# A change to a kernel

A Trainium2 kernel in raw Bass. Each change is traced through the code before it is run; then its result is given, and at the end why.

## The inputs

From the reference program:

~~~python
D_MODEL = 1024
BATCH = 1
SEQ = 1024
DEPTH = 1
DEC_BATCH = 1
DEC_SEQ = 32
PAST_LEN = 128
CHUNK = 64
PLE_DIM = 256
MIX_WIDTH = D_MODEL
CONV_CH = MIX_WIDTH // 2
POOL_CH = MIX_WIDTH - CONV_CH
CONV_K = 31
POOL_WINDOWS = (2, 4, 8, 16)
N_POOL_GROUPS = len(POOL_WINDOWS)
POOL_GROUP = POOL_CH // N_POOL_GROUPS
POOL_HIST = max(POOL_WINDOWS) - 1
IN_COLS = 2 * CONV_CH + POOL_CH
N_EXPERT_GROUPS = 4
EXPERTS_PER_GROUP = 8
N_EXPERTS = N_EXPERT_GROUPS * EXPERTS_PER_GROUP
TOP_K = 2
D_EXPERT = D_MODEL // 2
DISPATCH_BLOCK = 128
EPS = 1e-6
kernel_name = "hybrid_conv_pool_hmoe_stream_step"
~~~

The reference program's inputs, by name, type and shape:

~~~text
x_prompt: float32 [1, 1024, 1024]
x_sample: float32 [1, 32, 1024]
state_conv: float32 [1, 1, 30, 512]
state_pool: float32 [1, 1, 15, 512]
p_prompt: float32 [1, 1, 1024, 256]
p_sample: float32 [1, 1, 32, 256]
g_mix: float32 [1, 1024]
w_in: float32 [1, 1024, 1536]
w_dw: float32 [1, 31, 512]
b_dw: float32 [1, 512]
g_conv_ln: float32 [1, 512]
b_conv_ln: float32 [1, 512]
w_pw: float32 [1, 512, 512]
b_pw: float32 [1, 512]
w_pool: float32 [1, 4, 128, 128]
pool_scale: float32 [1, 512]
w_out: float32 [1, 1024, 1024]
g_ffn: float32 [1, 1024]
w_route_group: float32 [1, 1024, 4]
b_route_group: float32 [1, 4]
w_route_expert: float32 [1, 1024, 32]
b_route_expert: float32 [1, 32]
w_exp_gate: float32 [1, 32, 1024, 512]
w_exp_up: float32 [1, 32, 1024, 512]
w_exp_down: float32 [1, 32, 512, 1024]
g_ple: float32 [1, 1024]
w_ple_gate: float32 [1, 1024, 1024]
b_ple_gate: float32 [1, 1024]
w_ple_proj: float32 [1, 256, 1024]
g_final: float32 [1024]
~~~

## The kernel

This version passes the check below. Parts that the changes do not touch are left out, as marked.

~~~python
from contextlib import ExitStack
import concourse.bass as bass
from concourse import mybir
F32, F32R = mybir.dt.float32, mybir.dt.float32r
BF16, I32 = mybir.dt.bfloat16, mybir.dt.int32
ACT, ALU, AX = mybir.ActivationFunctionType, mybir.AluOpType, mybir.AxisListType
P = 128
D, SEQ, DEC, CH = 1024, 1024, 32, 512
PLE, TAPS, POOL_HIST, POOL_GROUPS = 256, 31, 15, 4
CONV_HIST = TAPS - 1
GROUPS, PER_GROUP, D_EXP = 4, 8, 512
EXPERTS = GROUPS * PER_GROUP
EPS = 1e-6
KD = D // P
KE = D_EXP // P
KC = CH // P
GAP = 32
# ... lines 18 to 27 left out
P_ALL = P_PHIST + POOL_HIST
BLOCK, SIDES = 64, P // 64
MAX_BLOCKS = (SEQ + DEC + BLOCK - 1) // BLOCK
MAX_EXTRA = 2 * (SEQ + DEC) // BLOCK
ITEMS = EXPERTS + MAX_EXTRA
# ... lines 33 to 35 left out
LATE = 5
# ... lines 37 to 41 left out
PIECES = GU + DOWN
LANDED = (32, 32, 32, 32, 16, 16)
def load_piece(eng, S, s, n, slot, e):
    if type(n) is not int or n >= 1:
        eng.wait_ge(S.raw_loaded[s], n * LANDED[s])
    if type(n) is not int:
        eng.sem_inc(S.waits_met, 1)
    if type(n) is not int or n >= 2:
        eng.wait_ge(S.w_ready[s], n - 1)
    if type(n) is not int:
        eng.sem_inc(S.waits_met, 1)
    raw = S.raw[:, slot, s, :]
    if s in GU:
        rows = slice(2 * P * s, 2 * P * s + 2 * P)
        for m in range(2):
            eng.dma_start(raw.rearrange("p (k m n) -> p k m n", k=2, m=2)[:, :, m, :],
                          S.w_experts[m][0, e, rows, :].rearrange("o (k p) n -> p (o k) n", p=P)).then_inc(S.raw_loaded[s], 16)
# ... lines 59 to 63 left out
def copy_piece(eng, S, n, s, items, on_act=None):
# ... lines 65 to 67 left out
    raw = S.raw[:, n % 2, s, :] if type(n) is int else S.raw[:, bass.ds(n % 2, 1), s, :]
    copy = eng.copy if on_act or (on_act is None and s in (0, 2, 4)) else eng.tensor_copy
    copy(S.work[s][:, :], raw).then_inc(S.w_ready[s], 1)
def gather_tokens(pool, S, i):
    if type(i) is int and i == 0:
        ids = S.item_tokens[:, 0:1]
    else:
        ids = S.ids[:, :]
        pool.tensor_copy(ids, S.item_tokens[:, bass.ds(i, 1)]).then_inc(S.ids_ready, 1)
        pool.wait_ge(S.ids_ready, i)
        pool.sem_inc(S.waits_met, 1)
    pool.indirect_dma_start(out=S.x_tokens[:, :], out_offset=None,
                            in_=S.h2_rows.rearrange("t (h n) -> (t h) n", h=SIDES),
# ... lines 81 to 93 stand in the diff
class Shared:
    pass
PARTS = ("g", "a", "u")
PART_AT = {"a": 0, "g": CH, "u": 2 * CH}
KH = KD // 2
HALF = D // 2
BATCHES = tuple((t,) for t in range(TILES))
DEEP = 6
GROUP_TILES = ((0,), (1, 2), (3, 4), (5, 6), (7, 8))
GROUPS_A = 3
PARTED = len(GROUP_TILES)
# ... lines 105 to 113 left out
def next_tap(count, of):
    for v, n in enumerate(of):
# ... lines 116 to 118 left out
def front(nc, S, i):
# ... lines 120 to 127 left out
    with ExitStack() as ctx:
        sb = lambda n, s, d=F32, at=ctx: at.enter_context(nc.sbuf_tensor(n, s, d))
        sem = lambda n: S.stack.enter_context(nc.semaphore(n))
        mean_of = sb("mean_of_channels", [P, P])
        gain = sb("g_mix_rows", [P, D])
# ... lines 133 to 136 left out
        with ExitStack() as over:
            S.p_rows, S.proj_w = sb("p_rows", [P, TILES, PLE], F32, over), sb("ple_proj", [P, PLE // P, D], F32, over)
# ... lines 139 to 141 left out
        with ExitStack() as first:
# ... lines 143 to 152 left out
            rows = sb("param_rows", [P_ALL, CH], F32, first)
            tail = sb("state_tail", [P, KC, 90], F32, first)
        wo_hi = sb("w_out_hi", [P, KD, D], F32R)
        with ExitStack() as at_lo:
            wo_raw1 = sb("w_out_raw", [P, KD, D], F32, at_lo)[:, :, half(1)]
        wo_lo = sb("w_out_lo", [P, KD, D], F32R)
# ... lines 159 to 167 left out
        x2 = [sb(f"x2_tile{j}", [P, D]) for j in range(3)]
        h2 = [sb(f"h2_tile{j}", [P, D]) for j in range(2)]
        gain2 = gain
        x, xn = S.room[0:DEEP], S.room[DEEP:2 * DEEP]
        conv, pooled, w_pw, w_pool, state_rows = S.conv, S.pooled, S.w_pw, S.w_pool, S.state_rows
        bank = [ctx.enter_context(nc.psum_tensor(f"bank{b}", [P, 512], F32)) for b in range(5)]
        taps_bank = ctx.enter_context(nc.psum_tensor("taps_bank", [P, 1024], F32))
# ... lines 175 to 178 left out
        x_loaded = [sem(f"x_loaded{j}") for j in range(3)]
        gain_loaded, par_loaded, const_set = sem("gain_loaded"), sem("par_loaded"), sem("const_set")
        squared, mean_ready, rstd_ready = S.squared[0], S.mean_ready[0], S.rstd_ready[0]
        norm_ready, turned, hi_ready, lo_ready = sem("norm_ready"), S.turned, S.hi_ready, S.lo_ready
        side_turned, side_left = sem("side_turned"), sem("side_left")
        w_loaded, w_hi_ready, w_split, z_ready = (
            {s: sem(f"{n}_{s}") for s in PARTS} for n in ("w_in_loaded", "w_in_hi_ready", "w_in_split", "z_ready"))
        inv_step = sem("inv_step")
        sig_ready, a_ready, a_whole, tail_read = S.sig_ready, sem("a_ready"), sem("a_whole"), sem("tail_read")
        conv_step, conv_done = sem("conv_step"), sem("conv_done")
        product_ready, product_added, taps_left = sem("product_ready"), sem("product_added"), sem("taps_left")
        u_left, u_whole, window_step, pool_done = sem("u_left"), sem("u_whole"), sem("window_step"), sem("pool_done")
        wo_loaded, wo_hi_ready, wo_split = [sem(f"w_out_loaded{h}") for h in range(2)], sem("w_out_hi_ready"), sem("w_out_split")
        mean_sum, centred, sq_ready, var_sum = sem("mean_sum"), sem("centred"), sem("sq_ready"), sem("var_sum")
        var_ready, ln_ready, diag_ready, bc_ready, scaled = (sem(n) for n in (
            "var_ready", "ln_rstd_ready", "diag_ready", "rstd_broadcast", "scaled"))
        c_ready, o_ready, o_hi_ready, o_left = sem("c_ready"), sem("o_product"), sem("o_hi_ready"), sem("o_left")
        out_ready, added, x2_loaded = sem("out_product"), sem("added"), S.x2_loaded
        row_loaded = sem("row_loaded")
        squared2, mean2, rstd2_ready, h2_ready = S.squared[1], S.mean_ready[1], S.rstd_ready[1], sem("h2_ready")
# ... lines 199 to 205 stand in the diff
                    if t >= DEEP:
                        sp.wait_ge(norm_ready, t - DEEP + 1)
                    if t >= 3:
                        sp.wait_ge(x_loaded[t % 3], 16 * (t // 3))
                    if t < TILES - 1:
                        sp.dma_start(x[t % DEEP], x_prompt[0, t * P:(t + 1) * P, :]).then_inc(x_loaded[t % 3], 16)
                    else:
                        sp.dma_start(x[t % DEEP][GAP:GAP + DEC, :], x_sample[0]).then_inc(x_loaded[t % 3], 16)
                def load_w(c, s):
                    if c > 0:
# ... lines 216 to 220 left out
                sp.dma_start(gain[:, :], i["g_mix"][0].partition_broadcast(P)).then_inc(gain_loaded, 16)
# ... lines 222 to 227 left out
                for at, part in ((0, i["w_dw"][0]), (P_BDW, i["b_dw"]), (P_GLN, i["g_conv_ln"]), (P_BLN, i["b_conv_ln"]),
                                 (P_BPW, i["b_pw"]), (P_SCALE, i["pool_scale"]), (P_CHIST, i["state_conv"][0, 0]),
                                 (P_PHIST, i["state_pool"][0, 0])):
                    sp.dma_start(rows[at:at + part.shape[0], :], part).then_inc(par_loaded, 16)
# ... lines 232 to 243 left out
                with sp.Fori(EXPERTS * BLOCK // P, ITEMS * BLOCK // P) as e:
                    sp.dma_start(S.y_rows[bass.ds(e * P, P), :].rearrange("p (j n) -> p j n", n=P),
                                 S.zero[:, :].unsqueeze(1).to_broadcast([P, KD, P])).then_inc(S.y_cleared, 16)
                rest = ITEMS * BLOCK % P
                sp.dma_start(S.y_rows[ITEMS * BLOCK - rest:ITEMS * BLOCK, :].rearrange("p (j n) -> p j n", n=P),
# ... lines 249 to 252 left out
                sp.dma_start(gain2[:, :], i["g_ffn"][0].partition_broadcast(P)).then_inc(row_loaded, 16)
                sp.dma_start(S.route_bias[:, 0:GROUPS], i["b_route_group"][0].partition_broadcast(P)).then_inc(row_loaded, 16)
                sp.dma_start(S.route_bias[:, GROUPS:], i["b_route_expert"][0].partition_broadcast(P)).then_inc(row_loaded, 16)
# ... lines 256 to 310 left out
            @block.gpsimd
# ... lines 312 to 391 left out
            @block.scalar
# ... lines 393 to 717 left out
            @block.vector
            def _(dve):
                def mean(t):
                    dve.wait_ge(squared, t + 1)
                    dve.tensor_scalar(ms[:, t:t + 1], ss[:, t:t + 1], 1.0 / D, EPS, ALU.mult, ALU.add).then_inc(mean_ready, 1)
# ... lines 723 to 748 left out
                def taps(count):
                    for _ in range(count):
# ... lines 751 to 754 left out
                        src, w = a_ext[c][:, cols.start + k:cols.stop + k], S.par[:, c, k:k + 1]
                        base = STEPS_BEFORE[v]
                        if k == 0:
# ... lines 758 to 763 left out
                            dve.tensor_scalar(acc, src, w, S.par[:, c, P_BDW:P_BDW + 1], ALU.mult, ALU.add).then_inc(conv_step, 1)
                        else:
                            dve.wait_ge(conv_step, base + k)
                            last = k == VEC_TAPS[v] - 1
                            dve.scalar_tensor_tensor(conv[:, c, cols] if last else acc, src, w, acc, ALU.mult, ALU.add)\
# ... lines 769 to 771 left out
                def window(c, e):
# ... lines 773 to 776 left out
                    src = u_ext if e == 0 else sums[(e - 1) % 2]
                    if e <= c:
                        d = 1 << e
                        first = 2 * d - 1
                        dve.tensor_tensor(sums[e % 2][:, first:], src[:, first:], src[:, first - d:U_PAD + COLS - d], ALU.add)\
# ... lines 782 to 784 left out
                    dve.tensor_tensor(src[:, U_PAD:U_PAD + 16], src[:, U_PAD:U_PAD + 16], inv[:, c, :], ALU.mult)\
# ... lines 786 to 788 left out
                    dve.scalar_tensor_tensor(pooled[:, c, :], src[:, U_PAD:], 1.0 / (2 << c), u_ext[:, U_PAD:],
# ... lines 790 to 800 left out
                def variance(m):
                    dve.wait_ge(var_sum, m + 1)
                    for j, t in enumerate(GROUP_TILES[m]):
                        n = rows_of[t]
                        dve.tensor_scalar(ln_var[0:n, t:t + 1], var_bank[0:n, j:j + 1], EPS, None, ALU.add).then_inc(var_ready, 1)
                def diagonals(m):
# ... lines 807 to 809 left out
                    for j, t in enumerate(GROUP_TILES[m]):
# ... lines 811 to 834 left out
                def mean_square(t):
                    dve.wait_ge(squared2, t + 1)
                    dve.tensor_scalar(ms2[:, t:t + 1], ss2[:, t:t + 1], 1.0 / D, EPS, ALU.mult, ALU.add).then_inc(mean2, 1)
# ... lines 838 to 1075 left out
            @block.tensor
            def _(pe):
# ... lines 1078 to 1112 left out
                def par_turn():
                    pe.wait_ge(par_loaded, 8 * 16)
                    for c in range(KC):
                        last = pe.transpose(taps_bank[:, c * P_ALL:(c + 1) * P_ALL], rows[:, c * P:(c + 1) * P], S.ident[0:P_ALL, 0:P_ALL])
# ... lines 1117 to 1166 left out
                def var_products(m):
# ... lines 1168 to 1170 left out
                    for j, t in enumerate(GROUP_TILES[m]):
# ... lines 1172 to 1176 left out
                def broadcast(m):
                    pe.wait_ge(centred, m + 1)
                    pe.wait_ge(diag_ready, GROUP_TILES[m][-1] + 1)
                    for j, t in enumerate(GROUP_TILES[m]):
# ... lines 1181 to 1201 left out
                def out_products(t, h):
                    m = next(g for g, ts in enumerate(GROUP_TILES) if t in ts)
# ... lines 1204 to 1306 left out
def routing(nc, S):
    T, E, G, C8 = TILES, EXPERTS, GROUPS, PER_GROUP
    with ExitStack() as ctx:
        sb = lambda n, s, d=F32: ctx.enter_context(nc.sbuf_tensor(n, s, d))
        sem = lambda n: S.stack.enter_context(nc.semaphore(n))
        bias = S.route_bias
        proj_out = [sb(f"projected{j}", [P, D]) for j in range(SLOTS)]
# ... lines 1314 to 1321 left out
        own_side, past = sb("own_side", [P, 1]), sb("past_sides", [P, SIDES - 1])
# ... lines 1323 to 1346 left out
        ps_rank = ctx.enter_context(nc.psum_tensor("ps_rank", [P, T, E], F32))
        ps_tot = ctx.enter_context(nc.psum_tensor("ps_tot", [P, T, E], F32))
        ps_items = ctx.enter_context(nc.psum_tensor("ps_items", [P, ITEMS], F32))
        flat_tot = ps_tot[:, :, :].rearrange("p t n -> p (t n)")
        ps_count_col, ps_count_row = flat_tot[0:E, 0:1], flat_tot[0:E, E:2 * E]
        ps_order, ps_starts = flat_tot[0:E, 2 * E:3 * E], flat_tot[:, 3 * E:5 * E + 1]
        ps_expert = S.route_bank[:, 0:E]
        KP = PLE // P
        p_t = [sb(f"p_turned{j}", [P, KP, P]) for j in range(2)]
        ps_pt = [ctx.enter_context(nc.psum_tensor(f"ps_pt{j}", [P, KP, P], F32)) for j in range(2)]
        ps_proj = ctx.enter_context(nc.psum_tensor("ps_proj", [P, D], F32))
        p_loaded, sample_loaded, proj_w_loaded = S.p_loaded, S.sample_loaded, S.proj_w_loaded
        p_turned, p_left, projected, proj_left = sem("p_turned"), sem("p_left"), sem("projected"), sem("proj_left")
        proj_stored = S.proj_stored
        made, exp_ready = sem("tables_made"), sem("exp_ready")
# ... lines 1362 to 1368 stand in the diff
                    sp.wait_ge(proj_left, 2 * t + 2)
                    sp.dma_start(S.proj_rows[t * P:(t + 1) * P, :], proj_out[t % SLOTS][:, :]).then_inc(proj_stored[t % SLOTS], 16)
                for s in (3, 4, 5):
                    load_piece(sp, S, s, 1, 1, slice(1, 2))
                for t in range(LATE):
                    store(t)
                sp.wait_ge(projected, 2 * LATE)
                sp.wait_ge(p_turned, T)
                for s in (0, 1, 2):
                    load_piece(sp, S, s, 1, 1, slice(1, 2))
                sp.wait_ge(S.y_cleared, 16 * (ITEMS * BLOCK // P - EXPERTS * BLOCK // P) + 16)
            @block.gpsimd
            def _(pool):
# ... lines 1382 to 1390 left out
                iota(own_ids[:, :], [[0, 1]], 0, SIDES)
                iota(tile_ids[:, :, :], [[0, 2], [SIDES * P, T]], 0, 0)
# ... lines 1393 to 1418 left out
            @block.scalar
            def _(act):
                def leave_p(t):
                    act.wait_ge(p_turned, t + 1)
                    if 2 <= t < LATE:
                        act.wait_ge(projected, 2 * t - 2)
                    out = p_t[t % 2][:, :, :] if t < LATE else S.p_late[:, t - LATE, :, :]
# ... lines 1426 to 1457 left out
            @block.tensor
            def _(pe):
# ... lines 1460 to 1492 left out
                def list_tokens(j):
                    for a in range(2 * T):
                        for h in range(SIDES):
# ... lines 1496 to 1526 left out
            @block.vector
            def _(dve):
# ... lines 1529 to 1565 left out
                dve.sem_inc(to_rank, 1)
                tt(g4[:, :, :], lg[:, :, 0:G], bc(best[:, :].unsqueeze(2), [P, T, G]), ALU.subtract)
                dve.sem_inc(to_exp, 1)
                ts(past[:, :], limit[:, 0:SIDES - 1], own_lane[:, :], None, ALU.is_le)
# ... lines 1570 to 1579 left out
                dve.sem_inc(to_rank, 1)
# ... lines 1581 to 1587 left out
                dve.sem_inc(to_rank, 1)
# ... lines 1589 to 1607 left out
                dve.sem_inc(to_place, 1)
                tt(row_parts[1][:, :, :], at_row[:, :, :], bc(flat(tile_ids[:, :, :]), [P, 2 * T, BLOCK]), ALU.mult)
                dve.sem_inc(to_place, 1)
# ... lines 1611 to 1614 left out
                dve.sem_inc(to_place, 1)
# ... lines 1616 to 1619 left out
                dve.sem_inc(S.tokens_ready, 1)
                tt(m2[:, :], m2[:, :], m1[:, :], ALU.subtract)
                dve.sem_inc(to_exp, 1)
# ... lines 1623 to 1627 left out
                step(dve.tensor_copy(S.out_row[:, :, :], s18[:, :, :]))
# ... lines 1629 to 1637 left out
                tt(S.gate[:, 0, :], best[:, :], gw[:, :], ALU.mult)
                tt(S.gate[:, 1, :], S.gate[:, 0, :], m2[:, :], ALU.mult)
def experts(nc, S, ple_gate, ple_proj, gains):
    with ExitStack() as ctx:
        sb = lambda n, s, d=F32: ctx.enter_context(nc.sbuf_tensor(n, s, d))
        sem = lambda n: S.stack.enter_context(nc.semaphore(n))
        work, w_ready, w_used = S.work, S.w_ready, S.w_used
        x = S.x_tokens
        x_t = sb("x_turned", [P, KD // SIDES, P])
        act_g, hid = sb("act_gate", [P, D_EXP // SIDES]), sb("hidden", [P, D_EXP // SIDES])
        h_t = sb("h_turned", [P, KE // SIDES, P])
# ... lines 1649 to 1656 stand in the diff
        y_left, y_stored = sem("y_left"), sem("y_stored")
        final_of = lambda eng: eng.value_load(S.last_item[0:1, 0:1], min_val=EXPERTS - 1, max_val=ITEMS - 1)
# ... lines 1659 to 1665 stand in the diff
                with sp.Fori(2, EXPERTS - 1, 2) as n:
                    for odd in range(2):
                        e = sp.value_load(S.expert_at[0:1, bass.ds(n + odd, 1)], min_val=0, max_val=EXPERTS - 1)
                        for s in PIECES:
                            load_piece(sp, S, s, n + odd, odd, bass.ds(e, 1))
                for s in range(4):
                    sp.wait_ge(w_ready[s], EXPERTS - 1)
                    sp.wait_ge(S.raw_loaded[s], LANDED[s] * EXPERTS)
                    sp.dma_start(S.raw[:, 0, s, :].rearrange("p (k n) -> p k n", n=D), ple_gate[:, 2 * s:2 * s + 2, :])\
                      .then_inc(S.raw_loaded[s], 16)
                for s in DOWN:
                    sp.wait_ge(w_ready[s], EXPERTS - 1)
                for j in range(SLOTS):
# ... lines 1679 to 1688 stand in the diff
                def gather(i):
                    pool.wait_ge(S.x_gathered, i * 16)
                    pool.wait_ge(x_turned, i)
                    pool.sem_inc(S.waits_met, 1)
                    gather_tokens(pool, S, i)
# ... lines 1694 to 1699 stand in the diff
                def take(now, before, slots, items):
                    with act.If(now != before):
                        for s in slots:
                            copy_piece(act, S, now, s, items)
                def leave_x(i):
                    act.wait_ge(x_turned, i + 1)
                    act.activation(x_t[:, :, :], ps_x[:, :, :], ACT.Copy).then_inc(xt_ready, 1)
                def leave_y(i):
                    act.wait_ge(w_used[DOWN[1]], i + 1)
                    act.wait_ge(y_stored, i * 16 * SIDES + 16 * SIDES)
                    act.activation(y[:, :], ps_y[:, :], ACT.Copy).then_inc(y_left, 1)
                def store_y(i):
                    act.wait_ge(y_left, i + 2)
                    for j in range(SIDES):
                        act.dma_start(S.y_rows[bass.ds(i * BLOCK, BLOCK), share(D, j)], y[side[j], :])\
                           .then_inc(y_stored, 16)
                def iteration(i, first=False, final=False):
# ... lines 1717 to 1729 left out
                    act.activation(h_t[:, :, :], ps_h[:, :, :], ACT.Copy).then_inc(ht_ready, 1)
                    if final:
                        store_y(i - 1)
                def gate_hi(s):
                    act.wait_ge(S.raw_loaded[s], LANDED[s] * EXPERTS + 16)
                    act.wait_ge(w_ready[s], EXPERTS)
                    act.activation(S.ple_hi[s][:, :], S.raw[:, 0, s, :], ACT.Copy).then_inc(S.ple_hi_ready, 1)
                act.sem_inc(y_left, 1)
                act.sem_inc(y_stored, 16 * SIDES)
                leave_x(0)
                iteration(0, first=True)
# ... lines 1741 to 1753 stand in the diff
                def take(now, before, slots, items):
                    with dve.If(now != before):
                        for s in slots:
                            copy_piece(dve, S, now, s, items)
                def iteration(i, first=False, final=False):
                    e = 0 if first else expert_of(dve, i)
                    if not final:
                        later = expert_of(dve, i + 1)
                        take(later, e, GU[1:2], i + 1)
                    dve.wait_ge(silu_ready, i + 1)
# ... lines 1764 to 1767 left out
                        take(e, expert_of(dve, i - 1), DOWN[1:2], i)
                iteration(0, first=True)
                with dve.Fori(1, end) as i:
                    iteration(i)
                iteration(end, final=True)
                for j in range(SLOTS):
                    dve.wait_ge(S.proj_stored[j], 16 * len(range(j, LATE, SLOTS)))
                for n, s in enumerate((0, 1)):
                    dve.wait_ge(S.raw_loaded[s], LANDED[s] * EXPERTS + 16)
                    dve.wait_ge(w_ready[s], EXPERTS)
# ... lines 1778 to 1783 stand in the diff
                end = final_of(pe)
                def turn_x(i):
                    pe.wait_ge(x_gathered, i * 16 + 16)
                    for k in range(KD // SIDES):
                        last = pe.transpose(ps_x[:, k, :], x[:, k * P:(k + 1) * P], S.ident[:, :])
                    last.then_inc(x_turned, 1)
                def gate_up(i, e, first=False):
                    pe.wait_ge(xt_ready, i + 1)
                    if not first:
                        pe.wait_ge(hid_ready, i)
                    for s in GU:
                        pe.wait_ge(w_ready[s], e + 1)
                        for k in (2 * s, 2 * s + 1):
                            w = work[s].rearrange("p (k m n) -> p k m n", k=2, m=2)[:, k % 2, :, :]
                            of, c = divmod(k, KD // SIDES)
                            for j in range(SIDES):
# ... lines 1800 to 1802 left out
                def down(i, e):
                    pe.wait_ge(ht_ready, i + 1)
                    pe.wait_ge(y_left, i + 1)
                    for s in DOWN:
                        pe.wait_ge(w_ready[s], e + 1)
                        for k in range(2 * (s - DOWN[0]), 2 * (s - DOWN[0]) + 2):
                            w = work[s].rearrange("p (k n) -> p k n", k=2)[:, k % 2, :]
                            of, c = divmod(k, KE // SIDES)
                            for j in range(SIDES):
                                last = pe.matmul(ps_y[side[j], :], h_t[:, c, side[of]], w[:, share(D, j)],
                                                 start=(k == 0), stop=(k == KE - 1))
                        last.then_inc(w_used[s], 1)
                def turn_hid(i):
                    pe.wait_ge(hid_ready, i + 1)
                    for k in range(KE // SIDES):
                        last = pe.transpose(ps_h[:, k, :], hid[:, k * P:(k + 1) * P], S.ident[:, :])
                    last.then_inc(hid_turned, 1)
                turn_x(0)
                gate_up(0, 0, first=True)
                turn_x(1)
                turn_hid(0)
                with pe.Fori(1, end) as i:
                    gate_up(i, expert_of(pe, i))
                    turn_x(i + 1)
                    down(i - 1, expert_of(pe, i - 1))
                    turn_hid(i)
                gate_up(end, EXPERTS - 1)
# ... lines 1830 to 1836 stand in the diff
    whole = [slice(0, D)]
    cols_in = lambda t: halves if t == 0 else whole
    cols_out = lambda t: halves if t == LAST else whole
    n_in = lambda t, j=0: j + 1 if t == 0 else t + 2
    n_out = lambda t, j=0: t + 1 + j
    done_in = lambda t: n_in(t, len(cols_in(t)) - 1)
    done_out = lambda t: n_out(t, len(cols_out(t)) - 1)
    with ExitStack() as ctx:
        sb = lambda n, s, d=F32: ctx.enter_context(nc.sbuf_tensor(n, s, d))
        sem = lambda n: S.stack.enter_context(nc.semaphore(n))
        room = S.room
        x2, y1, y2, x3, h3 = S.x2_in, room[0:2], room[2:4], room[4:7], room[7]
        proj = lambda t: S.proj_in[t % 2] if t < LATE else S.late_rows[t - LATE]
        more = [w[:, h * D:(h + 1) * D] for w in S.work for h in range(2)]
        out, junk, sgm, x4 = more[0:2], more[2:4], more[4], more[5]
        g_rows, b_rows, f_rows = S.g_ple_rows, S.b_ple_rows, S.g_final_rows
        h_hi, h_lo = ([sb(f"{n}{j}", [P, KD, P], F32R) for j in range(2)] for n in ("h3t_hi", "h3t_lo"))
        ss, ms, rstd = (sb(n, [P, 2, T + 1]) for n in ("ss6", "ms6", "rstd6"))
# ... lines 1855 to 1861 stand in the diff
        half_tiles, sigmoids = 2 * T, KC * CHUNKS
        squared, mean_ready, rstd_ready, x2_loaded = S.squared, S.mean_ready, S.rstd_ready, S.x2_loaded
        means_so_far = (len(BATCHES), T)
        x2_of = lambda t: 16 * len(range(t % 3, T, 3)) + t // 3 * 16 + 16
        biased, scaled = sem("biased"), sem("scaled6")
        x4_ready, out_ready = sem("x4_ready"), sem("out_ready")
        loads_of = lambda t: t // 2 * 16 + 16
        def weights(part, k, half):
            return part[k // 2][:, (k % 2) * D + half.start:(k % 2) * D + half.stop]
        with nc.Block() as block:
            @block.sync
            def _(sp):
# ... lines 1874 to 1881 left out
                def store(t):
                    for j, cols in enumerate(cols_out(t)):
                        sp.wait_ge(out_ready, n_out(t, j))
                        dst = y_prompt[0, t * P:(t + 1) * P, cols] if t < LAST else y_sample[0, :, cols]
                        rows = slice(0, P) if t < LAST else slice(GAP, GAP + DEC)
                        sp.dma_start(dst, out[t % 2][rows, cols]).then_inc(out_stored[t % 2], 16)
                for t in (2, 3):
                    load_x2(t)
                for t in range(T):
                    if t + 4 < T:
                        load_x2(t + 4)
                    if t + 2 < LATE:
                        load_proj(t + 2)
                    store(t)
                for j in range(2):
                    sp.wait_ge(out_stored[j], 16 * sum(len(cols_out(t)) for t in range(j, T, 2)))
            @block.gpsimd
            def _(pool):
                def fetch(t):
                    if t >= 2:
                        pool.wait_ge(y1_in[t % 2], loads_of(t - 2))
# ... lines 1903 to 1917 stand in the diff
                    if t + 2 < T:
                        fetch(t + 2)
                    if t + 1 < T:
                        power(0, t + 1)
                    if t > 0:
                        power(1, t - 1)
                power(1, LAST)
            @block.scalar
            def _(act):
                def square3(t):
# ... lines 1928 to 1936 left out
                    act.activation(junk[1][:, cols], x4[:, cols], ACT.Square, accum_out=ss[:, 1, t + j:t + j + 1])\
                       .then_inc(squared[1], 1)
                def to_hi(t):
                    for j, cols in enumerate(cols_in(t)):
                        ks = slice(cols.start // P, cols.stop // P)
                        act.wait_ge(turned, half_tiles + n_in(t, j))
                        if t >= 2:
                            act.wait_ge(gates, t - 1)
                        act.activation(h_hi[t % 2][:, ks, :], ps_h[t % 2][:, ks, :], ACT.Copy).then_inc(hi_ready, 1)
                def sigmoid(t, j):
# ... lines 1947 to 1953 stand in the diff
                square3(0)
                for t in range(T):
                    if t > 0:
                        sigmoid(t - 1, 0)
                    if t + 1 < T:
                        square3(t + 1)
                        to_hi(t + 1)
                    if t > 0:
                        square4(t - 1, 0)
                for j in range(2):
                    sigmoid(LAST, j)
                    square4(LAST, j)
            @block.vector
            def _(dve):
                def combine(t, j):
# ... lines 1969 to 1973 left out
                    if j == 0:
                        dve.wait_ge(x2_loaded[t % 3], x2_of(t))
                        dve.wait_ge(y1_in[t % 2], loads_of(t))
                    dve.scalar_tensor_tensor(x3[s][:, cols], y1[t % 2][:, cols], S.gate[:, 0, t:t + 1], x2[t % 2][:, cols],
                                             ALU.mult, ALU.add).then_inc(x3_part, 1)
                    if j == 0:
                        dve.wait_ge(y2_in[t % 2], loads_of(t))
                    dve.wait_ge(x3_part, n)
                    dve.scalar_tensor_tensor(x3[s][:, cols], y2[t % 2][:, cols], S.gate[:, 1, t:t + 1], x3[s][:, cols],
                                             ALU.mult, ALU.add).then_inc(x3_ready, 1)
# ... lines 1984 to 1989 stand in the diff
                    dve.tensor_scalar(ms[:, j, t:t + 1], ss[:, j, t:t + 1], 1.0 / D, EPS, ALU.mult, ALU.add)\
                       .then_inc(mean_ready[j], 1)
                def to_lo(t, j):
                    cols = cols_in(t)[j]
                    ks = slice(cols.start // P, cols.stop // P)
                    dve.wait_ge(hi_ready, half_tiles + n_in(t, j))
                    if t >= 2:
                        dve.wait_ge(gates, t - 1)
                    dve.tensor_tensor(h_lo[t % 2][:, ks, :], ps_h[t % 2][:, ks, :], h_hi[t % 2][:, ks, :].bitcast(F32),
# ... lines 1999 to 2004 stand in the diff
                        dve.wait_ge(scaled, done_out(t - 1))
                    dve.scalar_tensor_tensor(sgm[:, cols], ps_g[t % 2][:, cols], rstd[:, 0, t:t + 1], b_rows[:, cols],
                                             ALU.mult, ALU.add).then_inc(biased, 1)
                def finish(t, j):
                    cols = cols_out(t)[j]
                    dve.wait_ge(sig_ready, sigmoids + n_out(t, j))
                    if t < LATE:
                        dve.wait_ge(proj_loaded[t % 2], loads_of(t))
                    else:
                        dve.wait_ge(S.late_left, t - LATE + 1)
                    if t > 0:
                        dve.wait_ge(out_ready, done_out(t - 1))
                        dve.wait_ge(squared[1], T + t)
                    dve.tensor_tensor(x4[:, cols], proj(t)[:, cols], sgm[:, cols], ALU.mult).then_inc(scaled, 1)
                    dve.wait_ge(scaled, n_out(t, j))
                    dve.tensor_tensor(x4[:, cols], x4[:, cols], x3[t % 3][:, cols], ALU.add).then_inc(x4_ready, 1)
                def final(t, j):
                    cols = cols_out(t)[j]
                    dve.wait_ge(rstd_ready[1], means_so_far[1] + t + 1)
                    if t >= 2:
# ... lines 2025 to 2032 stand in the diff
                to_lo(0, 0)
                to_lo(0, 1)
                combine(1, 0)
                mean(0, 0)
                to_lo(1, 0)
                mean(0, 1)
                for t in range(1, T):
                    bias(t - 1, 0)
                    if t + 1 < T:
                        combine(t + 1, 0)
# ... lines 2043 to 2051 left out
                dve.tensor_scalar(ss[:, 0, T:T + 1], ss[:, 1, LAST:T], 1.0 / D, EPS, ALU.mult, ALU.add).then_inc(mean_ready[1], 1)
# ... lines 2053 to 2056 left out
                dve.scalar_tensor_tensor(ms[:, 1, LAST:T], ss[:, 1, T:T + 1], 1.0 / D, ss[:, 0, T:T + 1], ALU.mult, ALU.add)\
                   .then_inc(mean_ready[1], 1)
                final(LAST, 0)
                final(LAST, 1)
            @block.tensor
            def _(pe):
                def turn_h(t, j):
                    cols = cols_in(t)[j]
                    pe.wait_ge(h3_ready, n_in(t, j))
                    if t >= 2:
                        pe.wait_ge(lo_ready, half_tiles + done_in(t - 2))
                    for k in range(cols.start // P, cols.stop // P):
                        last = pe.transpose(ps_h[t % 2][:, k, :], h3[:, k * P:(k + 1) * P], S.ident[:, :])
                    last.then_inc(turned, 1)
# ... lines 2071 to 2082 stand in the diff
                    if t == 1:
                        pe.wait_ge(S.late_left, 4)
                    if t >= 2:
                        pe.wait_ge(biased, done_out(t - 2))
                    pe.wait_ge(lo_ready, half_tiles + n_in(t, 0))
                    for k in range(KH):
                        for half in halves:
                            product(t, k, half)
                    if t == 0:
                        pe.wait_ge(S.late_left, 3)
                    turn_h(t + 1, 0)
                    if t == 0:
                        pe.wait_ge(lo_ready, half_tiles + n_in(0, 1))
                    for k in range(KH, KD):
                        for half in halves:
# ... lines 2098 to 2101 left out
                for half in halves:
# ... lines 2103 to 2105 left out
def build(nc, i, o):
    S = Shared()
    S.x2_rows = nc.dram_tensor("x2_rows", [ROWS, D], F32).ap()
    S.h2_rows = nc.dram_tensor("h2_rows", [ROWS, D], F32).ap()
    S.proj_rows = nc.dram_tensor("proj_rows", [ROWS, D], F32).ap()
    S.y_rows = nc.dram_tensor("y_rows", [ITEMS * BLOCK, D], F32).ap()
    S.conv_p, S.pool_p, S.conv_s, S.pool_s = o["conv_p"], o["pool_p"], o["conv_s"], o["pool_s"]
    with ExitStack() as whole:
        S.stack = whole
        sb = lambda n, s, d=F32, at=whole: at.enter_context(nc.sbuf_tensor(n, s, d))
        S.ident, S.ones, S.minus_half = sb("ident", [P, P]), sb("ones", [P, P]), sb("minus_half", [P, 4])
        S.zero = sb("zero_rows", [P, P])
        S.route_bias = sb("route_bias", [P, GROUPS + EXPERTS])
        S.mix_w_loaded = whole.enter_context(nc.semaphore("mix_w_loaded"))
        S.p_cleared, S.p_loaded, S.sample_loaded, S.proj_w_loaded = (
            whole.enter_context(nc.semaphore(n)) for n in ("p_cleared", "p_loaded", "p_sample_loaded", "proj_w_loaded"))
        S.waits_met = whole.enter_context(nc.semaphore("waits_met"))
        S.routed = whole.enter_context(nc.semaphore("routed"))
        S.squared, S.mean_ready, S.rstd_ready = (
            [whole.enter_context(nc.semaphore(f"{n}{j}")) for j in range(2)] for n in ("squared", "mean_ready", "rstd_ready"))
        S.turned, S.hi_ready, S.lo_ready, S.sig_ready = (
            whole.enter_context(nc.semaphore(n)) for n in ("turned", "hi_ready", "lo_ready", "sig_ready"))
        S.proj_loaded = [whole.enter_context(nc.semaphore(f"proj_loaded{j}")) for j in range(2)]
        S.x2_loaded = [whole.enter_context(nc.semaphore(f"x2_loaded{j}")) for j in range(3)]
        S.raw_loaded, S.w_ready, S.w_used = (
            [whole.enter_context(nc.semaphore(f"{n}{s}")) for s in PIECES] for n in ("raw_loaded", "w_ready", "w_used"))
        S.ple_hi_ready, S.ple_split = (whole.enter_context(nc.semaphore(n)) for n in ("ple_hi_ready", "ple_split"))
        S.w_experts = (i["w_exp_gate"], i["w_exp_up"], i["w_exp_down"])
        S.par = sb("par", [P, KC, P_ALL])
# ... lines 2135 to 2142 left out
        S.conv, S.pooled = part(COLS, KC), part(COLS, KC)
        S.w_pw, S.w_pool = part(CH, KC), part(P, KC)
        S.state_rows = region[0:90, at[0]:at[0] + CH]
        S.diag = [region[:, at[0] + CH + j * P:at[0] + CH + (j + 1) * P] for j in range(2)]
        assert at[0] + CH + 2 * P <= 6 * PIECE
        S.state_stored, S.y_cleared = (whole.enter_context(nc.semaphore(n)) for n in ("state_stored", "y_cleared"))
        S.room = [region[:, j * D:(j + 1) * D] for j in range(12)]
        S.x2_in, S.proj_in = S.room[8:10], S.room[10:12]
        S.w_in = i["w_in"][0].rearrange("(k p) n -> p k n", p=P)
        with ExitStack() as routed:
            S.route_bank = routed.enter_context(nc.psum_tensor("ps_route", [P, 512], F32))
# ... lines 2154 to 2158 left out
            S.gate, S.out_row = sb("gates", [P, 2, TILES]), sb("out_rows", [P, 2, TILES], I32)
            S.last_item, S.item_expert = sb("last_item", [P, 1], I32), sb("item_expert", [P, ITEMS + 1], I32)
            S.item_tokens, S.expert_at = sb("item_tokens", [P, ITEMS], I32), sb("expert_at", [P, EXPERTS], I32)
            S.ids, S.x_tokens = sb("token_ids", [P, 1], I32), sb("x_tokens", [P, D // SIDES])
            S.ids_ready, S.tokens_ready, S.x_gathered = (
                whole.enter_context(nc.semaphore(n)) for n in ("ids_ready", "tokens_ready", "x_gathered"))
            S.p_late = sb("p_late", [P, TILES - LATE, PLE // P, P])
            S.late_projected, S.late_left = whole.enter_context(nc.semaphore("late_projected")), whole.enter_context(nc.semaphore("late_left"))
            blocks = lambda w: w[0].rearrange("(k p) n -> p k n", p=P)
            S.proj_stored = [whole.enter_context(nc.semaphore(f"proj_stored{j}")) for j in range(SLOTS)]
            routing(nc, S)
        S.late_w = sb("late_ple_proj", [P, PLE // P, D])
# ... lines 2171 to 2177 stand in the diff
    "y_prompt": (1, SEQ, D), "y_sample": (1, DEC, D), "conv_p": (1, 1, CONV_HIST, CH), "pool_p": (1, 1, POOL_HIST, CH),
    "conv_s": (1, 1, CONV_HIST, CH), "pool_s": (1, 1, POOL_HIST, CH),
}
def kernel(**inputs):
    import numpy as np
    import concourse.bacc as bacc
    from concourse.bass_utils import run_bass_kernel_spmd
    nc = bacc.Bacc("TRN2", target_bir_lowering=False, num_devices=1)
    arrays = {n: np.ascontiguousarray(a) for n, a in inputs.items()}
    ins = {n: nc.dram_tensor(n, a.shape, mybir.dt.from_np(a.dtype), kind="ExternalInput").ap() for n, a in arrays.items()}
    outs = {n: nc.dram_tensor(n, s, F32, kind="ExternalOutput").ap() for n, s in _OUTS.items()}
# ... lines 2189 to 2191 left out
~~~

## The check

Each version is built for the chip and then run in the instruction-level simulator with its race detector on. The run must end, and the outputs must be finite and agree with the reference within bounds. A version can fail by a data race, a semaphore race, a deadlock, NaN or inf, wrong values, a read of memory that it has not written, or a refusal by the build. The simulator fills memory that was never written with NaN and refuses most reads of bytes that still belong to an earlier tile.

## Change 1, to the kernel above

~~~diff
--- before.py
+++ after.py
@@ -81,13 +81,18 @@
                             in_offset=bass.IndirectOffsetOnAxis(ap=ids, axis=0)).then_inc(S.x_gathered, 16)
 def gate_lo(dve, S, s):
     dve.tensor_tensor(S.ple_lo[s][:, :], S.raw[:, 0, s, :], S.ple_hi[s][:, :].bitcast(F32), ALU.subtract).then_inc(S.ple_split, 1)
-def late_project(pe, S, t, ps):
+def gather_y(pool, S, t):
+    for k, (dst, got) in enumerate(((S.room[0:2], S.y1_in), (S.room[2:4], S.y2_in))):
+        pool.indirect_dma_start(out=dst[t % 2], out_offset=None, in_=S.y_rows[:, :],
+                                in_offset=bass.IndirectOffsetOnAxis(ap=S.out_row[:, k, t:t + 1], axis=0)).then_inc(got[t % 2], 16)
+def late_project(pe, S, t, ps, halves=(0, 1)):
     pe.wait_ge(S.proj_w_loaded, 32)
-    for h in range(2):
+    for h in halves:
         for k in range(PLE // P):
             half = slice(h * 512, (h + 1) * 512)
             last = pe.matmul(ps[:, half], S.p_late[:, t - LATE, k, :], S.late_w[:, k, half], start=(k == 0), stop=(k == PLE // P - 1))
-    last.then_inc(S.late_projected, 1)
+    if 1 in halves:
+        last.then_inc(S.late_projected, 1)
 def late_leave(act, S, t, ps):
     act.wait_ge(S.late_projected, t - LATE + 1)
     act.activation(S.late_rows[t - LATE], ps, ACT.Copy).then_inc(S.late_left, 1)
@@ -199,7 +204,7 @@
         h2_turned, h2t_ready = sem("h2_turned"), sem("h2t_ready")
         x2_stored, h2_stored = [sem(f"x2_stored{j}") for j in range(3)], [sem(f"h2_stored{j}") for j in range(2)]
         taps_of = [(c, slice(0, SPLIT)) for c in range(KC)] + [(c, slice(SPLIT, COLS)) for c in range(KC)]
-        with nc.Block() as block:
+        with nc.Block(no_gpsimd_drain=True) as block:
             @block.sync
             def _(sp):
                 def load_x(t):
@@ -1362,7 +1367,7 @@
         chain, to_exp, to_rank, ranked = sem("route_chain"), sem("to_exp"), sem("to_rank"), sem("ranked")
         to_place, placed = sem("to_place"), sem("placed")
         bc = lambda ap, shape: ap.to_broadcast(shape)
-        with nc.Block() as block:
+        with nc.Block(no_gpsimd_drain=True) as block:
             @block.sync
             def _(sp):
                 def store(t):
@@ -1649,8 +1654,8 @@
         y = sb("y_tile", [P, D // SIDES])
         psum = lambda n, s: ctx.enter_context(nc.psum_tensor(n, s, F32))
         ps_x, ps_gu = psum("ps_x", [P, KD // SIDES, P]), psum("ps_gate_up", [P, 2, D_EXP // SIDES])
-        ps_h, ps_y = psum("ps_h", [P, KE // SIDES, P]), psum("ps_y", [P, D // SIDES])
-        ps_late = psum("ps_late", [P, D])[:, :]
+        ps_h, ps_y = psum("ps_h", [P, KE, P])[:, 0:KE // SIDES, :], psum("ps_y", [P, D // SIDES])
+        ps_late = [psum(f"ps_late{j}", [P, D])[:, :] for j in range(2)]
         x_gathered = S.x_gathered
         x_turned, xt_ready = sem("x_turned"), sem("xt_ready")
         silu_ready, hid_ready, hid_turned, ht_ready = (sem(n) for n in ("silu_ready", "hid_ready", "hid_turned", "ht_ready"))
@@ -1659,7 +1664,7 @@
         expert_of = lambda eng, i: eng.value_load(S.item_expert[0:1, bass.ds(i, 1)], min_val=0, max_val=EXPERTS - 1)
         side = [slice(j * BLOCK, (j + 1) * BLOCK) for j in range(SIDES)]
         share = lambda width, j: slice(j * width // SIDES, (j + 1) * width // SIDES)
-        with nc.Block() as block:
+        with nc.Block(no_gpsimd_drain=True) as block:
             @block.sync
             def _(sp):
                 sp.dma_start(S.late_w[:, :, :], ple_proj).then_inc(S.proj_w_loaded, 16)
@@ -1679,10 +1684,11 @@
                     sp.wait_ge(S.proj_stored[j], 16 * len(range(j, LATE, SLOTS)))
                 for t in range(2):
                     sp.dma_start(S.x2_in[t], S.x2_rows[t * P:(t + 1) * P, :]).then_inc(S.x2_loaded[t], 16)
+                    if t == 0:
+                        sp.dma_start(S.g_ple_rows[:, :], gains[0].partition_broadcast(P)).then_inc(S.g_ple_loaded, 16)
                     sp.dma_start(S.proj_in[t], S.proj_rows[t * P:(t + 1) * P, :]).then_inc(S.proj_loaded[t], 16)
-                for rows, src in zip((S.g_ple_rows, S.b_ple_rows, S.g_final_rows), gains):
+                for rows, src in zip((S.b_ple_rows, S.g_final_rows), gains[1:]):
                     sp.dma_start(rows[:, :], src.partition_broadcast(P)).then_inc(S.ple_rows_loaded, 16)
-                sp.wait_ge(S.ple_rows_loaded, 48)
             @block.gpsimd
             def _(pool):
                 n_last = final_of(pool)
@@ -1694,6 +1700,10 @@
                 gather(1)
                 with pool.Fori(1, n_last) as i:
                     gather(i + 1)
+                pool.wait_ge(S.ple_split, 4)
+                pool.wait_ge(y_stored, n_last * 16 * SIDES + 32 * SIDES)
+                pool.sem_inc(S.waits_met, 1)
+                gather_y(pool, S, 0)
             @block.scalar
             def _(act):
                 end = final_of(act)
@@ -1741,13 +1751,12 @@
                 with act.Fori(1, end) as i:
                     iteration(i)
                 iteration(end, final=True)
-                gate_hi(2)
-                gate_hi(3)
                 leave_y(end)
                 store_y(end)
-                late_leave(act, S, LATE, ps_late)
-                act.wait_ge(y_stored, end * 16 * SIDES + 32 * SIDES)
-                act.sem_inc(S.waits_met, 1)
+                gate_hi(2)
+                late_leave(act, S, LATE, ps_late[1])
+                gate_hi(3)
+                late_leave(act, S, LATE + 1, ps_late[0])
             @block.vector
             def _(dve):
                 end = final_of(dve)
@@ -1778,6 +1787,9 @@
                     dve.tensor_copy(S.ple_hi[s][:, :], S.raw[:, 0, s, :]).then_inc(S.ple_split, 1)
                     dve.wait_ge(S.ple_split, 2 * n + 1)
                     dve.wait_ge(w_ready[DOWN[s]], EXPERTS)
+                    gate_lo(dve, S, s)
+                for n, s in enumerate((2, 3)):
+                    dve.wait_ge(S.ple_hi_ready, n + 1)
                     gate_lo(dve, S, s)
             @block.tensor
             def _(pe):
@@ -1830,7 +1842,10 @@
                 down(end - 1, expert_of(pe, end - 1))
                 turn_hid(end)
                 down(end, EXPERTS - 1)
-                late_project(pe, S, LATE, ps_late)
+                late_project(pe, S, LATE, ps_late[1])
+                late_project(pe, S, LATE + 1, ps_late[0])
+                pe.wait_ge(S.late_left, 1)
+                late_project(pe, S, LATE + 2, ps_late[1])
 def embedding_gate(nc, S, y_prompt, y_sample):
     T, LAST = TILES, TILES - 1
     halves = [slice(0, 512), slice(512, D)]
@@ -1855,7 +1870,7 @@
         psum = lambda n, s: ctx.enter_context(nc.psum_tensor(n, s, F32))
         ps_g, ps_h = [psum(f"ps_gate{j}", [P, D]) for j in range(2)], [psum(f"ps_h3t{j}", [P, KD, P]) for j in range(2)]
         ps_h1 = ps_h[1][:, :, :].rearrange("p k n -> p (k n)")
-        y1_in, y2_in, out_stored = ([sem(f"{n}{j}") for j in range(2)] for n in ("y1_gathered", "y2_gathered", "out_stored"))
+        y1_in, y2_in, out_stored = S.y1_in, S.y2_in, [sem(f"out_stored{j}") for j in range(2)]
         proj_loaded = S.proj_loaded
         x3_part, x3_ready, h3_ready, gates = (sem(n) for n in ("x3_part", "x3_ready", "h3_ready", "gates_ready"))
         turned, hi_ready, lo_ready, sig_ready = S.turned, S.hi_ready, S.lo_ready, S.sig_ready
@@ -1903,15 +1918,11 @@
                         pool.wait_ge(y2_in[t % 2], loads_of(t - 2))
                         pool.wait_ge(x3_ready, done_in(t - 2))
                     pool.sem_inc(S.waits_met, 1)
-                    for k, (dst, got) in enumerate(((y1, y1_in), (y2, y2_in))):
-                        pool.indirect_dma_start(out=dst[t % 2], out_offset=None, in_=S.y_rows[:, :],
-                                                in_offset=bass.IndirectOffsetOnAxis(ap=S.out_row[:, k, t:t + 1], axis=0))\
-                            .then_inc(got[t % 2], 16)
+                    gather_y(pool, S, t)
                 def power(j, t):
                     pool.wait_ge(mean_ready[j], means_so_far[j] + (t + 1 if j == 0 else done_out(t)))
                     pool.tensor_tensor(rstd[:, j, t:t + 1], ms[:, j, t:t + 1], S.minus_half[:, 0:1], ALU.pow)\
                         .then_inc(rstd_ready[j], 1)
-                fetch(0)
                 fetch(1)
                 power(0, 0)
                 for t in range(T):
@@ -1947,7 +1958,6 @@
                     cols = cols_out(t)[j]
                     act.wait_ge(biased, n_out(t, j))
                     act.activation(sgm[:, cols], sgm[:, cols], ACT.Sigmoid).then_inc(sig_ready, 1)
-                late_leave(act, S, LATE + 1, ps_g[1][:, :])
                 late_leave(act, S, LATE + 2, ps_h1)
                 to_hi(0)
                 late_leave(act, S, LATE + 3, ps_g[1][:, :])
@@ -1984,6 +1994,8 @@
                     dve.wait_ge(x3_ready, n)
                     if t > 0:
                         dve.wait_ge(turned, half_tiles + done_in(t - 1))
+                    if t == 0 and j == 0:
+                        dve.wait_ge(S.g_ple_loaded, 16)
                     dve.tensor_tensor(h3[:, cols], x3[s][:, cols], g_rows[:, cols], ALU.mult).then_inc(h3_ready, 1)
                 def mean(j, t):
                     dve.wait_ge(squared[j], T + t + 1)
@@ -1999,6 +2011,8 @@
                                       ALU.subtract).then_inc(lo_ready, 1)
                 def bias(t, j):
                     cols = cols_out(t)[j]
+                    if t == 0:
+                        dve.wait_ge(S.ple_rows_loaded, 32)
                     dve.wait_ge(gates, n_out(t, j))
                     dve.wait_ge(rstd_ready[0], means_so_far[0] + t + 1)
                     if t > 0:
@@ -2025,8 +2039,6 @@
                         dve.wait_ge(out_stored[t % 2], loads_of(t - 2))
                     dve.scalar_tensor_tensor(out[t % 2][:, cols], x4[:, cols], rstd[:, 1, t:t + 1], f_rows[:, cols],
                                              ALU.mult, ALU.mult).then_inc(out_ready, 1)
-                gate_lo(dve, S, 2)
-                gate_lo(dve, S, 3)
                 dve.wait_ge(S.ple_split, 6)
                 combine(0, 0)
                 combine(0, 1)
@@ -2071,12 +2083,10 @@
                 def product(t, k, half):
                     return matmul3(pe, ps_g[t % 2][:, half], h_hi[t % 2][:, k, :], h_lo[t % 2][:, k, :],
                                    weights(S.ple_hi, k, half), weights(S.ple_lo, k, half), k == 0, k == KD - 1)
-                late_project(pe, S, LATE + 1, ps_g[1])
-                late_project(pe, S, LATE + 2, ps_h1)
+                late_project(pe, S, LATE + 3, ps_g[1], (0,))
                 turn_h(0, 0)
+                late_project(pe, S, LATE + 3, ps_g[1], (1,))
                 turn_h(0, 1)
-                pe.wait_ge(S.late_left, 2)
-                late_project(pe, S, LATE + 3, ps_g[1])
                 for t in range(LAST):
                     if t == 0:
                         pe.wait_ge(S.ple_split, 6)
@@ -2171,7 +2181,8 @@
         S.late_rows = [w[:, h * D:(h + 1) * D] for w in S.work[3:5] for h in range(2)]
         S.ple_lo += [sb(f"ple_lo{s}", [P, PIECE], F32R) for s in range(2, 4)]
         S.g_ple_rows, S.b_ple_rows, S.g_final_rows = (sb(n, [P, D]) for n in ("g_ple_rows", "b_ple_rows", "g_final_rows"))
-        S.ple_rows_loaded = whole.enter_context(nc.semaphore("ple_rows_loaded"))
+        S.ple_rows_loaded, S.g_ple_loaded = (whole.enter_context(nc.semaphore(n)) for n in ("ple_rows_loaded", "g_ple_loaded"))
+        S.y1_in, S.y2_in = ([whole.enter_context(nc.semaphore(f"{n}{j}")) for j in range(2)] for n in ("y1_gathered", "y2_gathered"))
         experts(nc, S, blocks(i["w_ple_gate"]), blocks(i["w_ple_proj"]), (i["g_ple"][0], i["b_ple_gate"][0], i["g_final"]))
         embedding_gate(nc, S, o["y_prompt"], o["y_sample"])
 _OUTS = {
~~~

### Trace

1. Hunks in diff order.
   - `gather_y` is new: it writes `S.room[0:2]` and `S.room[2:4]` and increments `S.y1_in`, `S.y2_in`. `late_project` gains `halves`.
   - The front, routing and experts blocks take `no_gpsimd_drain=True`.
   - Experts PSUM: `ps_h` is widened to `[P, KE, P]`, and `ps_late` becomes two `[P, D]` tensors.
   - SP: `g_ple_rows` gets its own semaphore, and the wait for 48 goes.
   - Pool: it waits on `ple_split` 4 and on `y_stored`, then gathers tile 0.
   - ACT: the tail is reordered, a second `late_leave` is added, and the `y_stored` wait goes.
   - DVE: `gate_lo` 2 and 3 move into experts.
   - PE: `LATE+1` and `LATE+2` move into experts.
   - Gate block: the gather semaphores come from `S`, `fetch(0)` goes, one `late_leave` goes, waits on `g_ple_loaded` and `ple_rows_loaded` 32 are added, and `LATE+3` is split by half.
   - Build: the new semaphores are made before `experts`.

2. PSUM space in experts. `ps_x` is 4×128×4 = 2048 bytes, `ps_gu` 2×256×4 = 2048, `ps_h` now 4×128×4 = 2048, `ps_y` 512×4 = 2048, and each `ps_late` 4096. The total is 16384 bytes, exactly 8 banks. Does another tensor hold a bank? `S.route_bank` belongs to the `routed` stack, which has closed. The front block uses 5 + 2 banks plus that route bank, so all eight are available. The space closes.

3. Bank positions. Allocated in order, `ps_x` is bank 0, `ps_gu` 1, `ps_h` 2, `ps_y` 3, `ps_late[0]` 4-5 and `ps_late[1]` 6-7. In the gate block `ps_g[0]` is 0-1, `ps_g[1]` 2-3, `ps_h[0]` 4-5 and `ps_h[1]` 6-7. PE writes tile `LATE+2` into `ps_late[1]` in experts, while ACT reads it with `late_leave(act, S, LATE + 2, ps_h1)` in the next block. Are the bytes the same? Yes, banks 6-7 in both, 1024 floats flat. All were written by the two 512-column halves, so nothing there is unwritten. Nothing in the gate block writes banks 6-7 first: `turn_h(1, 0)` is behind `pe.wait_ge(S.late_left, 3)`. What remains is that the read uses a newer tensor name over bytes written under the old one. These are plain address allocations, and the Trainium skill does not say that a name matters. This stays the main residual risk.

4. Counts for the late tiles. `late_projected` becomes 1, 2, 3 in experts for `LATE`, `LATE+1`, `LATE+2`, and 4 with half 1 of `LATE+3`. A call with `(0,)` does not increment. The readers wait for 1, 2, 3, 4 in the same order. `ps_late[1]` is reused by `LATE+2` after `pe.wait_ge(S.late_left, 1)`, which ACT gives once it has read `LATE`. `ps_late[0]` is used once.

5. Could ACT and PE block each other at the experts tail? PE runs `down(end)`, then projects `LATE` and `LATE+1`, then waits for `late_left` 1. ACT runs `leave_y(end)`, which needs `w_used[DOWN[1]]` at end+1 from that `down`, then `store_y`, `gate_hi(2)`, `late_leave`. `gate_hi(2)` needs `raw_loaded[2]` at 32·32+16 = 1040 and `w_ready[2]` at 32. SP issues that load after its own waits on the earlier copies, none of which depends on the tail. No cycle forms.

6. Destination of `late_leave(LATE + 1)`. `S.late_rows[1]` is the second half of `S.work[3]`, a gate/up piece last read by PE in `gate_up(end, ...)`. PE issues the late projections after that, and the Trainium skill states that matmuls complete in program order, so `late_projected` 2 covers the read. `late_rows[2]` and `[3]` are in `work[4]` and are still written only in the gate block.

7. DVE split counts. For `n = 0` the copy gives `ple_split` 1 and `gate_lo` 2; for `n = 1` they give 3 and 4. The new loop waits for `ple_hi_ready` 1 and 2, produced by `gate_hi(2)` and `gate_hi(3)` in that order, and gives 5 and 6. Each `gate_hi` already waited for its raw load, so DVE's raw read is ordered through it. `ple_lo[2:4]` are tensors of their own, made before `experts`. DVE has passed the `proj_stored` waits too, should they lie on routing's old memory. The gate block still waits for 6.

8. Early gather. `room[0]` and `room[2]` are columns 0..1023 and 2048..3071 of the region. With `room[8:10]` as `x2_in` behind the DOWN waits, raw slot 0 pieces of 2048 floats fit: piece 0 covers `room[0:2]`, piece 1 `room[2:4]`. Does something still read them? The last readers are the copy and `gate_lo` for `s` 0 and 1, finished at `ple_split` 4, which Pool awaits. The region's exact layout line is left out, but the wait covers both pieces. Pieces 2 and 3 remain untouched by this gather.

9. Are all `y_rows` written? `y_stored` starts with 16·2 = 32 from `sem_inc`, and each of end+1 items adds 32: the total is 32·end + 64. Pool waits for `n_last * 32 + 64`, the full total, with `n_last` and `end` from the same `last_item`. At end = 31 both are 1056. No partial DMA count can pass. The cleared rows were awaited in routing. `S.out_row` was written by DVE in routing. The store DMAs also read `y_tile`, whose bytes are freed afterwards; Pool's wait precedes its arrival at the block end, so the removed ACT wait is replaced.

10. Gather semaphores. Tile 0 raises `y1_in[0]` and `y2_in[0]` to 16; `combine(0, 0)` waits `loads_of(0)` = 16. `fetch(2)` first waits for 16, then raises to 32, and `loads_of(2)` is 32. Tile 8 gives 80, and `loads_of(8)` = 80. `fetch(1)` remains after the boundary, so no count is lost or doubled.

11. Gain rows. `g_rows` is first read by the `h3` multiply, and tile 0, half 0 waits `g_ple_loaded` 16, its sole DMA. `ple_rows_loaded` now has two DMAs, 32 in all; `bias` at `t == 0` waits for 32 before reading `b_rows`. `final` reads `f_rows` later on the same queue. All three tensors exist before their DMAs, and the issues stay behind the `proj_stored` waits.

12. `LATE+3` in the gate block. Half 0 writes bank 2, half 1 bank 3, formerly `ps_h` and `ps_y`, whose ACT readers ended in experts. The transposes between them go to banks 4-5, whose `late_leave(LATE + 1)` is also in experts. ACT's `to_hi(0)` needs both transposes, which need only `h3_ready`. PE then reaches `late_left` 3 (ACT's first gate step) and, at `t == 1`, 4. The first `product` into `ps_g[1]` is behind that 4, so no bank pair meets unordered.

13. `no_gpsimd_drain=True`. In experts the Pool copies are awaited by `ids_ready` and the final gather by `y1_in` and `y2_in`. In the gate block `power` uses semaphores. Most Pool lines of front and routing are left out, so a Pool write never signalled there cannot be excluded; the printed lines show none.

14. Semaphore total: one net new name beside roughly 150 printed.

15. Forecast: no printed line leaves an access open. The riskiest new access is the `ps_h1` read of `ps_late[1]` bytes, closed by matching banks 6-7 and `late_projected` 3; next is the early gather, closed by `ple_split` 4 and the full `y_stored` count. Small doubts remain about the name change and the omitted Pool drains. A pass is expected.

Verdict before the run: it passes the check (chance of passing: 77 in 100).

### Result

The version read memory that it had not written, or went out of bounds.

~~~text
RuntimeError: Attempt to read data for psum tensor ps_h3t1 (id: 23) accessed memory that's potentially conflicting with
  - ps_late1 (line 1655, 
~~~

## Trying a fix

Step 3 named this read. `ps_h3t1` (id 23) is `ps_h[1]`, read through `ps_h1` by `late_leave` for `LATE + 2`; `ps_late1`, made by the `psum` helper at line 1655, owns the written bytes. The message is cut there. The read must use `ps_late[1]`, in experts.

~~~diff
--- before.py
+++ after.py
@@ -1758,4 +1758,5 @@
                 gate_hi(3)
                 late_leave(act, S, LATE + 1, ps_late[0])
+                late_leave(act, S, LATE + 2, ps_late[1])
             @block.vector
             def _(dve):
@@ -1959,5 +1960,4 @@
                     act.wait_ge(biased, n_out(t, j))
                     act.activation(sgm[:, cols], sgm[:, cols], ACT.Sigmoid).then_inc(sig_ready, 1)
-                late_leave(act, S, LATE + 2, ps_h1)
                 to_hi(0)
                 late_leave(act, S, LATE + 3, ps_g[1][:, :])
~~~

Tile `LATE + 2` is now written and read under one name, and `late_left` reaches 3 in experts. PE needs only `late_left` 1 for that projection, which ACT gives earlier, so no cycle forms. The new risk is the earlier write to `late_rows[2]` in `work[4]`: its last printed reader is `down(end)`, and `late_projected` 3 comes after it on PE. A race behind the first error, around the early gather or a left-out Pool line, remains possible but less likely. Chance of passing: 83 in 100.

The patched version passed the check.

The run confirms that both accesses to tile `LATE + 2` under one tensor satisfy the check; the patched version was not run on a chip. The patch removes the reported fault, which is one of the check's ownership rule, and keeps the change, but gives up reading that tile in the gate block, beside its work. By the code it mends nothing that a chip would have met. "The read must use `ps_late[1]`, in experts" is too strong: returning the projection to the gate block under `ps_h1`, as before the change, would also put the write and the read under one tensor. That would take back a part of the change, and it was not run.

## Why change 1 failed

The rule is the check's own: it "refuses most reads of bytes that still belong to an earlier tile". Before the change PE projected this tile in the gate block, so the later tensor was written before ACT read it.

By the code a chip would likely be unharmed (not run): the banks coincide, `late_projected` 3 orders the read after the matmuls, and no printed line writes banks 6-7 in between.

The trace in hindsight. Step 3 went wrong. It found the very pair of write and read, and then discounted it with "These are plain address allocations", though it kept the point as "the main residual risk". It was assumed that equal addresses were enough, while the check's own text refuses such a read. The diff removes `late_project(pe, S, LATE + 2, ps_h1)` from the gate block and keeps the read. Together with the check's rule, that showed the fault. Step 15 repeated the mistake: it called the `ps_h1` read "closed by matching banks 6-7 and `late_projected` 3" and left only a small doubt about the name.

Step 8 inferred the piece positions, because the region's layout line is left out, and step 15 rests on that inference for the early gather; the run of the patched version reported no fault there. The bank sums of steps 2 and 3 recount correctly, 16384 bytes and banks 6-7. The patched version leaves those addresses as they were and moves only the read.

To carry over. When a change moves a producer into an earlier allocation scope but leaves its reader on a tensor of a later scope, check under which tensor the bytes were last written; equal banks and a correct semaphore do not satisfy this simulator's ownership check.
